# A change to a kernel

A Trainium2 kernel in Tile. Each change is traced through the code before it is run; then its result is given, and at the end why.

## The inputs

From the reference program:

~~~python
D_MODEL = 1024
BATCH = 1
SEQ = 512
DEPTH = 1
HEAD_DIM = 64
MOBA_HEADS = 8
MOBA_BLOCK = 256
MOBA_TOPK = 3
DSA_HEADS = 8
DSA_MAX_TOPK = 256
IDX_HEADS = 8
IDX_DIM = 64
N_GROUPS = 4
EXPERTS_PER_GROUP = 8
N_EXPERTS = N_GROUPS * EXPERTS_PER_GROUP
EXPERT_TOPK = 2
EXPERT_FF = 512
DISPATCH_BLOCK = 256
Q_CHUNK = 128
ROPE_THETA = 10000.0
RMS_EPS = 1e-6
NEG = -1e30
MOBA_WIDTH = MOBA_HEADS * HEAD_DIM
DSA_WIDTH = DSA_HEADS * HEAD_DIM
IDX_SCALE = (IDX_HEADS * IDX_DIM) ** -0.5
IN_SIZES = (MOBA_WIDTH,) * 3 + (DSA_WIDTH,) * 3 + (IDX_HEADS * IDX_DIM, IDX_DIM, IDX_HEADS, D_MODEL, D_MODEL)
IN_COLS = sum(IN_SIZES)
SPLIT_POINTS = tuple(int(v) for v in np.cumsum(IN_SIZES)[:-1])
kernel_name = "hybrid_moba_dsa_hier_moe_block"
_drawn_inputs = setup_inputs
def setup_inputs(seed: int = 0) -> dict:
    key = jax.random.key(seed)
    ks = jax.random.split(key, 16)
    nrm = jax.random.normal
    f32 = jnp.float32
    return {
        "x": nrm(ks[0], (BATCH, SEQ, D_MODEL), f32),
        "g_mix": 1.0 + 0.02 * nrm(ks[1], (DEPTH, D_MODEL), f32),
        "w_in": nrm(ks[2], (DEPTH, D_MODEL, IN_COLS), f32) * D_MODEL ** -0.5,
        "w_proj_a": nrm(ks[3], (DEPTH, MOBA_WIDTH, D_MODEL), f32) * MOBA_WIDTH ** -0.5,
        "w_proj_b": nrm(ks[4], (DEPTH, DSA_WIDTH, D_MODEL), f32) * DSA_WIDTH ** -0.5,
        "w_out": nrm(ks[5], (DEPTH, D_MODEL, D_MODEL), f32) * D_MODEL ** -0.5,
        "g_ffn": 1.0 + 0.02 * nrm(ks[6], (DEPTH, D_MODEL), f32),
        "w_group": nrm(ks[7], (DEPTH, D_MODEL, N_GROUPS), f32) * D_MODEL ** -0.5,
        "b_group": 0.01 * nrm(ks[8], (DEPTH, N_GROUPS), f32),
        "w_expert": nrm(ks[9], (DEPTH, D_MODEL, N_EXPERTS), f32) * D_MODEL ** -0.5,
        "b_expert": 0.01 * nrm(ks[10], (DEPTH, N_EXPERTS), f32),
        "w1": nrm(ks[11], (DEPTH, N_EXPERTS, D_MODEL, EXPERT_FF), f32) * D_MODEL ** -0.5,
        "w3": nrm(ks[12], (DEPTH, N_EXPERTS, D_MODEL, EXPERT_FF), f32) * D_MODEL ** -0.5,
        "w2": nrm(ks[13], (DEPTH, N_EXPERTS, EXPERT_FF, D_MODEL), f32) * EXPERT_FF ** -0.5,
        "g_final": 1.0 + 0.02 * nrm(ks[14], (D_MODEL,), f32),
    }
def setup_inputs(seed=0):
    import zlib
    import numpy as np
    out = dict(_drawn_inputs(seed))
    spreads = {}
    factors = {'g_mix': 2.706, 'b_group': 15.181, 'b_expert': 14.289, 'g_final': 8.255, 'g_ffn': 4.466}
    for name, (base, spread) in spreads.items():
        noise = np.random.default_rng([zlib.crc32(name.encode()), seed]).standard_normal(out[name].shape)
        drawn = base * np.exp(spread * noise) if base else spread * noise
        out[name] = __import__('jax').numpy.asarray(drawn.astype(out[name].dtype))
    for name, factor in factors.items():
        out[name] = (out[name] * factor).astype(out[name].dtype)
    return out
~~~

## The kernel

This version passes the check below. Parts that the changes do not touch are left out, as marked.

~~~python
import math
from contextlib import ExitStack
import numpy as np
import concourse.bass as bass
import concourse.tile as tile
from concourse import mybir
from concourse._compat import with_exitstack
F32 = mybir.dt.float32
F32R = mybir.dt.float32r
BF16 = mybir.dt.bfloat16
F16 = mybir.dt.float16
I32 = mybir.dt.int32
# ... lines 13 to 15 left out
AX = mybir.AxisListType
PSUM = bass.MemoryType.PSUM
P = 128
T = 512
D = 1024
NT = T // P
NK = D // P
DH = 64
NH = 8
TOPK = 128
NE = 32
NG = 4
# ... lines 28 to 34 stand in the diff
DROP = -3e38
# ... lines 36 to 42 stand in the diff
    def put(name, a):
        first = sum(p.shape[1] for p in parts)
        C_COLS[name] = (first, a.shape[1])
        parts.append(a.astype(np.float32))
    p = np.arange(P)[:, None]
    c = np.arange(P)[None, :]
    put("ident", (p == c) * 1.0)
    put("ones", np.ones((P, P)))
    put("slot", np.broadcast_to(np.arange(CAP)[None, :] - BIGPOS, (P, CAP)))
    put("iota", np.broadcast_to(np.arange(NE)[None, :], (P, NE)))
    put("tri", (p < c) * 1.0)
    return np.concatenate(parts, 1)
def _rope_block():
    inv = np.power(np.float32(10000.0), -np.arange(0, DH, 2, dtype=np.float32) / np.float32(DH))
    ang = np.arange(T, dtype=np.float32)[None, :] * inv.astype(np.float32)[:, None]
    cs = np.tile(np.repeat(np.cos(ang), 2, 0), (2, 1))
    sn = np.tile(np.stack([-np.sin(ang), np.sin(ang)], 1).reshape(DH, T), (2, 1))
    mask = np.zeros((P, T), np.float32)
    mask[:, T - P:] = np.where(np.arange(P)[None, :] <= np.arange(P)[:, None], 0.0, NEG)
    return np.stack([cs, sn, mask], 1).astype(np.float32)
CONST = _const_block()
ROPE = _rope_block()
# ... lines 65 to 67 left out
        "ga": 3656, "gb": 4680}
PAIRS = np.arange(DH).reshape(2, DH // 2).T.reshape(-1)
def _chunk_cols(name):
    base, n = BASE[name[:2]], int(name[2:])
    if name[0] in "qk":
        return (base + DH * (4 * n + np.arange(4))[:, None] + PAIRS[None, :]).reshape(-1)
    return base + CW * n + np.arange(CW)
PRIO = 500
# ... lines 76 to 82 stand in the diff
    def add(self, pool, n, prefix):
        self.idle += [(pool, f"{prefix}{i}") for i in range(n)]
    def get(self, shape, dtype, name):
        assert self.idle, name
        assert math.prod(shape[1:]) * mybir.dt.size(dtype) <= 8192, (name, shape)
        place = self.idle.pop(0)
        self.count += 1
        t = place[0].tile(shape, dtype, tag=place[1], name=f"{name}_{self.count}")
        self.held[id(t)] = (place, t)
        return t
    def free(self, *tiles):
# ... lines 94 to 101 stand in the diff
    sm = ctx.enter_context(tc.tile_pool(name="sm", bufs=2))
    big = ctx.enter_context(tc.tile_pool(name="big", bufs=1))
    pm = ctx.enter_context(tc.tile_pool(name="pm", bufs=3, space=PSUM))
    pa = ctx.enter_context(tc.tile_pool(name="pa", bufs=2, space=PSUM))
    pt_ = ctx.enter_context(tc.tile_pool(name="pt_", bufs=2, space=PSUM))
    pb = ctx.enter_context(tc.tile_pool(name="pb", bufs=1, space=PSUM))
    S = Slots()
    S.add(big, N_SLOTS, "s")
    first_half = ExitStack()
    wp, t2r = [first_half.enter_context(tc.tile_pool(name=n, bufs=1, side="right")) for n in ("wp", "t2r")]
    upto_heads = ExitStack()
    c1, t2p = [upto_heads.enter_context(tc.tile_pool(name=n, bufs=1)) for n in ("c1", "t2p")]
    temps = {"r": (t2r, 8), "e": (t2p, 4), "p": (t2p, 3)}
    def t2(shape, dtype=F32, name="t2", tag="r"):
        return temps[tag][0].tile(shape, dtype, tag=tag, name=name, bufs=temps[tag][1])
    def small(shape, name, dtype=F32):
        return sm.tile(shape, dtype, tag=name, name=name)
    def bank(name="mm"):
        return pm.tile([P, 512], F32, tag="mm", name=name)
    def split(hi, lo, raw, eng):
        act.copy(hi, raw)
        eng.tensor_tensor(lo, raw, hi.bitcast(F32), ALU.subtract)
    def halves_of(hi, lo, src, place=None):
        n = hi.shape[2]
        for a in range(0, NK, 4):
            raw = wp.tile([P, 4, n], F32, tag="raw", name="raw", bufs=N_RAW) if place is None else place[:, a:a + 4]
            sp.dma_start(out=raw, in_=src[:, a:a + 4])
            split(hi[:, a:a + 4], lo[:, a:a + 4], raw, pool if a else dve)
            yield
    def w_pair(n=CW):
        return [wp.tile([P, NK, n], F32R, tag=name, name=name, bufs=2) for name in ("wh", "wl")]
    def load_split(src, pair=None, place=None):
        hi, lo = pair or w_pair()
        for _ in halves_of(hi, lo, src, place):
            pass
        return hi, lo
    def load_w_out(n, place=None):
        return load_split(w_out[n], [S.get([P, NK, CW], F32R, h) for h in ("woh", "wol")], place)
    xg = cp.tile([P, NK], F32, name="xg")
    sp.dma_start(out=xg, in_=g_mix)
    raws = [S.get([P, NK, n], F32, "raw") for n in (P, CW)]
    wki = w_pair(P)
    load_ki = halves_of(*wki, w_ki, raws[0])
    xraw = [S.get([P, 4, T], F32, "xraw") for _ in range(2)]
    xh = [S.get([P, 4, T], F32R, "xh") for _ in range(2)]
    xl = [S.get([P, 4, T], F32R, "xl") for _ in range(2)]
# ... lines 148 to 153 left out
        sp.dma_start(out=r, in_=xT[:, k])
        act.activation(h, r, AF.Copy, scale=xg[:, k:k + 1])
# ... lines 156 to 160 left out
    cb = cp.tile([P, C_COLS["tri"][0]], F32, name="cb")
    sp.dma_start(out=cb, in_=const[:, :cb.shape[1]])
# ... lines 163 to 165 left out
    ident, ones = cst("ident"), cst("ones")
# ... lines 167 to 174 left out
    junk = S.get([P, 2, D], F32, "junk")
    for t in range(NT):
        xt = xtok[t // 2][:, t % 2]
        sp.dma_start(out=xt, in_=x[t * P:(t + 1) * P])
        act.activation(junk[:, t % 2], xt, AF.Square, accum_out=ssq[:, t:t + 1])
    sp.dma_start(out=rc, in_=rope)
# ... lines 181 to 186 left out
    def proj_T(w, col, ps, ks=range(NK)):
        hi, lo = w
# ... lines 189 to 209 left out
    def rope_of(ps, rows=P):
# ... lines 211 to 220 left out
        w, ps = chunk(name), []
# ... lines 222 to 233 left out
    def k_stack(name, ps):
        br, n = name[1], int(name[2])
# ... lines 236 to 238 left out
        ks = K[name[1:]] = S.get([P, 4, T], F32R, name)
# ... lines 240 to 249 left out
    def v_proj(name):
        v = V[name[1]] = S.get([P, NT, 512], F32, name)
        for n in range(2):
            hi, lo = chunk(f"{name}{n}")
            for t in range(NT):
                ps = bank()[:, :CW]
                sl = slice(t * P, (t + 1) * P)
# ... lines 257 to 263 left out
    Q, K, V = {}, {}, {}
# ... lines 265 to 270 left out
    ps_k = [pa.tile([P, 512], F32, tag="sc", name="ps_k") for _ in range(2)]
    run(proj_T(w_k0, 0, ps_k[0]))
    rps = pt_.tile([P, 512], F32, tag="tr", name="rps")
# ... lines 274 to 294 left out
    def idx_scores():
# ... lines 296 to 300 left out
        for heads, i in [(range(h, h + 4), i) for h in (0, 4) for i in range(1, NT)]:
            n = (i + 1) * P
            sc = bias_b[i]
# ... lines 304 to 315 left out
    def topk(i):
        sc = bias_b[i]
        for _ in range(TOPK // 8):
# ... lines 319 to 327 left out
    def attend(quad, work):
        br, n4 = quad[0], int(quad[1])
        qs, ks, klo, v = Q[quad], K[quad], K[br], V[br]
        bias_of = causal if br == "a" else sparse
        oh, ol = oT[br]
# ... lines 333 to 341 left out
                ps = pa.tile([P, 512], F32, tag="sc", name="ps")
# ... lines 343 to 352 left out
        def transposes(pr, i):
            n = (i + 1) * P
            pts[pr, i] = []
            for e in es.pop((pr, i)):
                tr = pt_.tile([P, 512], F32, tag="tr", name="tr")
# ... lines 358 to 362 left out
        def values(pr, i):
            if i == 0:
                ops[pr] = pb.tile([P, 512], F32, tag="o", name="ops")
# ... lines 366 to 387 left out
    def gate(w, b):
        ps = bank()
# ... lines 390 to 392 left out
        act.activation(g, g, AF.Tanh, scale=0.5)
# ... lines 394 to 401 left out
    def branch_out(wo, br, b):
        oh, ol = oT[br]
        py = bank()
# ... lines 405 to 431 left out
    def together(g1, g2, share):
        owed = 0.0
        for c in g1:
            yield c
            owed += share
            while owed >= 1:
                owed -= 1
                c = next(g2, None)
                if c is not None:
                    yield c
        yield from g2
    def pair_of_outputs():
        return S.get([P, 4, T], F32R, "oh"), S.get([P, 4, T], F32R, "ol")
    def others():
        yield from qk("qi0")
        yield from together(qk("qi1", "qa1", "ka1"), idx_scores(), RATIO)
        yield "a1"
        yield from v_proj("vb")
        yield from qk("qb0", "kb0")
        yield "b0"
        yield from merge_a()
        S.free(*oT["a"])
        yield from qk("qb1", "kb1")
        yield "b1"
        yield from gates_b()
        yield "end"
# ... lines 458 to 463 left out
    S.free(K["a"], V["a"])
# ... lines 465 to 469 left out
    x2 = []
    def x2t(t):
        return x2[t // 2][:, t % 2]
    for t in range(NT):
        if t % 2 == 0:
            x2.append(S.get([P, 2, D], F32, "x2"))
        sp.dma_start(out=x2t(t), in_=x[t * P:(t + 1) * P])
    run_to(work, "b1")
    attend("b1", work)
    run_to(work, "end")
# ... lines 480 to 524 stand in the diff
            ws.append(load_w_out(2))
            raw3 = wp.tile([P, NK, CW], F32, tag="wh", name="raw3", bufs=2)
            sp.dma_start(out=raw3, in_=w_out[3])
            fetch(len(S.idle))
        for b in range(2):
            c = 2 * n + b
            g, py = gb[c], None
            gen = branch_out(wo, "b", b)
# ... lines 533 to 537 left out
            dve.scalar_tensor_tensor(g, g, 1.0, py, ALU.add, ALU.mult)
            m = ma[c // 4][:, c % 4]
            dve.tensor_tensor(m, m, g, ALU.add)
            for t in range(NT):
                mv, h, l = m[:, t * P:(t + 1) * P], mt[t][:, 0, c], mt[t][:, 1, c]
                act.activation(h, mv, AF.Copy, scale=0.5)
                dve.scalar_tensor_tensor(l, mv, 0.5, h.bitcast(F32), ALU.mult, ALU.subtract)
    S.free(*oT["b"], *ma)
    ws.append([S.get([P, NK, CW], F32R, h) for h in ("woh", "wol")])
    for a in range(0, NK, 4):
        hi, lo = [w[:, a:a + 4] for w in ws[3]]
        split(hi, lo, raw3[:, a:a + 4], pool if a else dve)
# ... lines 550 to 556 stand in the diff
    wr = t2([P, NK, NL], name="wr", tag="silu")
    misc = t2([P, 5 * P], name="misc", tag="xs")
    tri = misc[:, 0:P]
    sp.dma_start(out=tri, in_=const[:, C_COLS["tri"][0]:])
    sp.dma_start(out=wr, in_=w_r)
    for k in range(NK):
        dve.tensor_scalar(wr[:, k], wr[:, k], gfk[:, k:k + 1], 1.0 / H2, ALU.mult, ALU.mult)
    def x2_chunk(n, t, between={}):
        hi, lo = ws[n]
        ps = bank()[:, :CW]
        for k in range(NK):
            for f, *args in between.get(k, ()):
                f(*args)
            a = mt[t][:, 0, k]
            pe.matmul(ps, a, hi[:, k], start=k == 0, stop=False)
            pe.matmul(ps, a, lo[:, k], start=False, stop=False)
            pe.matmul(ps, mt[t][:, 1, k], hi[:, k], start=False, stop=k == NK - 1)
        o = x2t(t)[:, n * CW:(n + 1) * CW]
        dve.tensor_tensor(o, ps, o, ALU.add)
# ... lines 576 to 584 stand in the diff
    ssp, pre = cp.tile([P, NT, 4], F32, name="ssp"), cp.tile([P, NT], F32, name="pre")
    zero = t2([P, NT * NL], name="zero", tag="gsel")
    dve.memset(zero, 0.0)
    pe.matmul(lps[:, :NT * NL], ident, zero, start=True, stop=False, skip_group_check=True)
    seq = [(n, t) for n in range(2) for t in range(NT)] + [(n, t) for t in range(NT) for n in (2, 3)]
    xts = {}
    def turn(n, t):
        xc = x2t(t)[:, n * CW:(n + 1) * CW]
        tr = pa.tile([P, 512], F32, tag="sc", name="xtr")
        for k in range(2):
            pe.transpose(tr[:, k * P:(k + 1) * P], xc[:, k * P:(k + 1) * P], ident)
        a = P + 2 * P * (seq.index((n, t)) % 2)
        xs = xts[n, t] = misc[:, a:a + 2 * P].rearrange("p (k q) -> p k q", k=2)
        act.copy(xs, tr[:, :CW].rearrange("p (k q) -> p k q", k=2))
        junk = t2([P, CW], name="junk", tag="gsel")
        act.activation(junk, xc, AF.Square, accum_out=ssp[:, t, n:n + 1])
        if n == 2:
            dve.tensor_reduce(pre[:, t:t + 1], ssp[:, t, 0:3], AX.X, ALU.add)
            dve.tensor_scalar(pre[:, t:t + 1], pre[:, t:t + 1], 1.0 / (D * H2 * H2), EPS / (H2 * H2), ALU.mult, ALU.add)
        if n == 3:
            r = rs2[:, t:t + 1]
            dve.scalar_tensor_tensor(r, ssp[:, t, 3:4], 1.0 / (D * H2 * H2), pre[:, t:t + 1], ALU.mult, ALU.add)
            pool.tensor_tensor(r, r, half[:, 0:1], ALU.pow)
    def logits(n, t):
        xs = xts.pop((n, t))
        for k in range(2):
            pe.matmul(lps[:, t * NL:(t + 1) * NL], xs[:, k], wr[:, 2 * n + k], start=False, stop=n + k == 4,
                      skip_group_check=True)
    routes = {}
    def route(t):
        lg = small([P, NL], "lg")
        dve.scalar_tensor_tensor(lg, lps[:, t * NL:(t + 1) * NL], rs2[:, t:t + 1], br, ALU.mult, ALU.add)
        gv, gi = small([P, 8], "gv"), small([P, 8], "gi", U32)
        dve.max(gv, lg[:, :8])
        dve.max_index(gi, gv, lg[:, :8])
        pen = small([P, NG], "pen")
        dve.tensor_scalar(pen, iota[:, :NG], gi[:, 0:1], NEG, ALU.not_equal, ALU.mult)
        el = lg[:, 8:]
        eg = el.rearrange("p (g e) -> p g e", g=NG)
        dve.tensor_tensor(eg, eg, pen.unsqueeze(2).to_broadcast([P, NG, EPG]), ALU.add)
        ev_, ei = small([P, 8], "ev"), small([P, 8], "ei", U32)
        dve.max(ev_, el)
# ... lines 627 to 643 stand in the diff
        dve.tensor_scalar(d4, lg[:, :NG], gv[:, 0:1], None, ALU.subtract)
        act.activation(d4, d4, AF.Exp, accum_out=gs)
        e2 = small([P, 1], "e2")
        dve.tensor_tensor(e2, ev_[:, 1:2], ev_[:, 0:1], ALU.subtract)
        act.activation(e2, e2, AF.Exp)
        g1, g2 = small([P, 1], "g1"), small([P, 1], "g2")
        dve.scalar_tensor_tensor(g1, e2, 1.0, gs, ALU.add, ALU.mult)
        dve.reciprocal(g1, g1)
        dve.tensor_tensor(g2, g1, e2, ALU.mult)
        ef = small([P, 1], "ef")
        dve.tensor_copy(ef, ei[:, 1:2])
# ... lines 655 to 691 stand in the diff
            fetch(len(S.idle))
        if (n, t) == seq[-1]:
            in_order.enter_context(tc.manual_schedule(engines={mybir.EngineType.PE, mybir.EngineType.DVE}))
            x2_chunk(n, t, {3: [(turn, n - 1, t)], 6: [(logits, n - 1, t)]})
        else:
            x2_chunk(n, t)
        if n < 2 and t == NT - 1:
            S.free(*ws[n])
            fetch(2 - n)
        if n == 3:
            S.free(mt[t])
            if t % 2 == 0:
                fetch(1)
        if (n, t) not in seq[-2:]:
            turn(n, t)
            logits(n, t)
            if n == 3:
                route(t)
                place(t)
                gates(t)
                h2_parts(t)
        if n == 2 and t == NT - 1:
# ... lines 714 to 951 stand in the diff
    def pk(a, nk):
        return np.ascontiguousarray(a.reshape(nk, P, -1).transpose(1, 0, 2))
# ... lines 954 to 959 stand in the diff
        "w_ch": np.stack([pk(w_in[:, _chunk_cols(n)], NK) for n in CHUNKS]),
# ... lines 961 to 973 stand in the diff
    import concourse.tile as _tile
    from concourse import mybir as _mybir
    from concourse.bass_utils import run_bass_kernel_spmd as _run
    nc = _bacc.Bacc("TRN2", target_bir_lowering=False, num_devices=1)
    laid = host_layout(inputs)
    arrays, args = {}, []
    for name in ORDER:
        a = laid[name]
        arrays[f"in_{name}_dram"] = a
        args.append(nc.dram_tensor(f"in_{name}_dram", a.shape, _mybir.dt.from_np(a.dtype), kind="ExternalInput").ap())
    args.append(nc.dram_tensor("out_0_dram", (T, D), F32, kind="ExternalOutput").ap())
    with _tile.TileContext(nc, schedule_with_timeline_sim=True) as tc:
        layer_kernel(tc, *args)
    r = _run(nc, [arrays], core_ids=[0])
    return r.results[0]["out_0_dram"].reshape(1, T, D)
~~~

## The check

Each version is built for the chip and then run in the instruction-level simulator with its race detector on. The run must end, and the outputs must be finite and agree with the reference within bounds. A version can fail by a data race, a semaphore race, a deadlock, NaN or inf, wrong values, a read of memory that it has not written, or a refusal by the build. The simulator fills memory that was never written with NaN and refuses most reads of bytes that still belong to an earlier tile. Tile gives a tile its slot at its first write; tiles of one tag take their slots in the order in which the code first writes them, while other ready work may be reordered; a deadlock over slots is found when the kernel is built.

## Change 1, to the kernel above

~~~diff
--- before.py
+++ after.py
@@ -28,7 +28,10 @@
 EPG = 8
 NL = 40
 FF = 512
-CAP = 64
+CAP = 32
+QE = 4
+NQ = NE // QE
+PIECES = 24
 CW = 256
 EPS = 1e-6
 NEG = -1e30
@@ -36,7 +39,6 @@
 BIGPOS = 1048576.0
 IDX_SCALE = (8 * 64) ** -0.5
 H2 = 1024.0
-LAST_COLS = ((0, 512), (512, 768), (768, 1024))
 C_COLS = {}
 def _const_block():
     parts = []
@@ -76,7 +78,7 @@
 SHARE = {"a0": (9.1, 4.4), "a1": (10.2, 3.4), "b0": (15.8, 6.3), "b1": (5, 3.7)}
 RATIO = 0.55
 N_RAW = 3
-N_SLOTS, N_LEFT, N_RIGHT = 14, 3, 7
+N_SLOTS, N_LEFT, N_RIGHT = 14, 3, 4
 class Slots:
     def __init__(self):
         self.idle, self.held, self.count = [], {}, 0
@@ -94,8 +96,8 @@
         for t in tiles:
             self.idle.append(self.held.pop(id(t))[0])
 @with_exitstack
-def layer_kernel(ctx: ExitStack, tc: tile.TileContext, xT, x, w_ki, w_ch, w_ab, w_out, g_mix, g_ffn8, g_ffnk, g_fin, w_r, b_r,
-                 w1, w3, w2, const, rope, out):
+def layer_kernel(ctx: ExitStack, tc: tile.TileContext, xT, x, w_ki, w_ch, w_ab, w_out, g_mix, g_ffnk, g_fin, w_r, b_r,
+                 w_e, const, rope, out):
     nc = tc.nc
     pe, act, dve, pool, sp = nc.tensor, nc.scalar, nc.vector, nc.gpsimd, nc.sync
     cp = ctx.enter_context(tc.tile_pool(name="cp", bufs=1))
@@ -480,45 +482,31 @@
     S.free(K["b"], V["b"], *xh, *xl)
     upto_heads.close()
     S.add(ctx.enter_context(tc.tile_pool(name="more0", bufs=1, reuse_waits="tile")), N_LEFT, "m0")
-    def halves():
-        for e in range(0, NE, 2):
-            for m in range(3):
-                for part in range(len(LAST_COLS) if m == 2 and e == NE - 2 else 2):
-                    for s in range(2):
-                        yield e + s, m, part
-    todo = list(halves())
-    gfn = []
-    have = {}
-    def load_half(dst, src, part, by_columns=False):
-        if by_columns:
-            c0, c1 = LAST_COLS[part]
-            src = src.rearrange("(p k) f -> p k f", p=P)[:, :, c0:c1]
-            sp.dma_start(out=dst[:, :4 * (c1 - c0)].rearrange("p (k f) -> p k f", k=4), in_=src)
-        else:
-            src = src.rearrange("(p k) f -> p (k f)", p=P)
-            sp.dma_start(out=dst, in_=src[:, part * 2048:(part + 1) * 2048])
+    todo = [(q, i) for q in range(NQ) for i in range(PIECES)]
+    gfn, have, kept = [], {}, [2]
     def fetch(n):
         for _ in range(n):
-            if not todo or len(S.idle) < 2 and len(todo) == 6 or not S.idle:
+            if not todo or len(S.idle) <= kept[0] * (todo[0][0] == NQ - 1):
                 return
-            e, m, part = todo.pop(0)
-            if (e, m, part) == (NE - 2, 2, 0):
+            if todo[0] == (NQ - 1, PIECES - 4) and not gfn:
                 gfn.append(S.get([P, D], F32, "gfn"))
                 sp.dma_start(out=gfn[0], in_=g_fin)
-            t = S.get([P, 2048], F32, "we")
-            load_half(t, (w1, w3, w2)[m][e], part, m == 2 and e >= NE - 2)
-            have[e, m, part] = t
-    def spend(e, m, part):
-        S.free(have.pop((e, m, part)))
+                if not S.idle:
+                    return
+            q, i = todo.pop(0)
+            have[q, i] = S.get([P, QE * FF], F32, "we")
+            sp.dma_start(out=have[q, i], in_=w_e[q, i])
+    def spend(q, i):
+        S.free(have.pop((q, i)))
         fetch(1)
     mt = [S.get([P, 2, NK, P], F32R, "mt") for _ in range(NT)]
     ws = [load_w_out(n) for n in range(2)]
     br = cp.tile([P, NL], F32, name="br")
     gfk = cp.tile([P, NK], F32, name="gfk")
     gf8 = cp.tile([P, NK], F32, name="gf8")
-    for dst, src in ((br, b_r), (gfk, g_ffnk), (gf8, g_ffn8)):
+    for dst, src in ((br, b_r), (gfk, g_ffnk)):
         sp.dma_start(out=dst, in_=src)
-    dve.tensor_scalar(gf8, gf8, 1.0 / H2, None, ALU.mult)
+    dve.tensor_scalar(gf8, gfk, 1.0 / H2, None, ALU.mult)
     for n in range(4):
         wo = wbs[n] if n < 2 else branch_w(1, n)
         if n == 3:
@@ -550,7 +538,7 @@
     in_order.close()
     first_half.close()
     tb = ctx.enter_context(tc.tile_pool(name="tb", bufs=1, side="right", reuse_waits="tile"))
-    temps.update({n: (tb, b) for n, b in (("sel", 1), ("gsel", 1), ("selT", 1), ("silu", 1), ("xs", 1))})
+    temps.update({n: (tb, b) for n, b in (("sel", 1), ("gsel", 1), ("selT", 1), ("silu", 2), ("hT", 2), ("xs", 1), ("y", 3))})
     S.add(ctx.enter_context(tc.tile_pool(name="more1", bufs=1, side="right", reuse_waits="tile")), N_RIGHT, "m1")
     ordered = ExitStack()
     ordered.enter_context(tc.manual_schedule(engines={mybir.EngineType.SP}))
@@ -576,9 +564,8 @@
     E = {}
     G = cp.tile([P, NT, NE], F32, name="G")
     pos = cp.tile([P, NT, NE], F32, name="pos")
-    ecum = cp.tile([P, NE], F32, name="ecum")
+    ecum = cp.tile([P, 2, NE], F32, name="ecum")
     rs2 = cp.tile([P, NT], F32, name="rs2")
-    dve.memset(ecum, 0.0)
     iota = cst("iota")
     h2 = []
     lps = pb.tile([P, 512], F32, tag="o", name="lps")
@@ -627,17 +614,18 @@
         dve.max_index(ei, ev_, el)
         o1 = small([P, NE], "o1")
         dve.tensor_scalar(o1, iota, ei[:, 0:1], None, ALU.is_equal)
-        E[t] = small([P, NE], "E")
+        E[t] = sm.tile([P, NE], F32, tag=f"E{t % 2}", name="E")
         dve.scalar_tensor_tensor(E[t], iota, ei[:, 1:2], o1, ALU.is_equal, ALU.add)
         routes[t] = lg, gv, ev_, ei, o1
     def place(t):
         pps = pt_.tile([P, 512], F32, tag="tr", name="pps")
-        pe.matmul(pps[:, :NE], tri, E[t], start=True, stop=t == 0)
-        if t > 0:
-            pe.matmul(pps[:, :NE], ones, ecum, start=False, stop=True)
+        pe.matmul(pps[:, :NE], tri, E[t], start=True, stop=t % 2 == 0)
+        if t % 2:
+            pe.matmul(pps[:, :NE], ones, E[t - 1], start=False, stop=True)
         dve.scalar_tensor_tensor(pos[:, t], E[t], -BIGPOS, pps[:, :NE], ALU.mult, ALU.add)
         one_hot(sel[:, t:t + 1], 0, t, 1)
-        dve.tensor_tensor(ecum, ecum, E[t], ALU.add)
+        if t % 2:
+            dve.tensor_tensor(ecum[:, t // 2], E[t - 1], E[t], ALU.add)
     def gates(t):
         lg, gv, ev_, ei, o1 = routes.pop(t)
         d4, gs = small([P, NG], "d4"), small([P, 1], "gs")
@@ -655,37 +643,37 @@
         dve.tensor_scalar(G[:, t], iota, ef, g2, ALU.is_equal, ALU.mult)
         dve.scalar_tensor_tensor(G[:, t], o1, g1, G[:, t], ALU.mult, ALU.add)
     def h2_parts(t):
-        hv = x2t(t).rearrange("p (q k) -> p q k", k=NK)
-        ho, lo = [h2[t // 2][:, t % 2, part].rearrange("p k q -> p q k") for part in range(2)]
-        for a in (0, 64):
-            q, r = slice(a, a + 64), rs2[:, t:t + 1]
+        hv = x2t(t).rearrange("p (k q) -> p k q", k=NK)
+        ho, lo = [h2[t // 2][:, t % 2, part] for part in range(2)]
+        for a in (0, 4):
+            q, r = slice(a, a + 4), rs2[:, t:t + 1]
             act.activation(ho[:, q], hv[:, q], AF.Copy, scale=r)
             if a and t >= NT - 2:
                 dve.scalar_tensor_tensor(lo[:, q], hv[:, q], r, ho[:, q], ALU.mult, ALU.subtract)
             else:
-                f = t2([P, 64, NK], name="f", tag="selT")
+                f = t2([P, 4, P], name="f", tag="selT")
                 act.activation(f, hv[:, q], AF.Copy, scale=r)
                 pool.tensor_tensor(lo[:, q], f, ho[:, q], ALU.subtract)
     fetch(len(S.idle))
     slot = cst("slot")
-    def one_hot(dst, e, t0, nt):
-        dve.tensor_tensor(dst, slot.unsqueeze(1).unsqueeze(1).to_broadcast([P, nt, 2, CAP]),
-                          pos[:, t0:t0 + nt, e:e + 2].unsqueeze(3).to_broadcast([P, nt, 2, CAP]), ALU.is_equal)
-    def gather_block(ps, sel, width, t, ks):
+    def one_hot(dst, e, t0, nt, pos=pos):
+        dve.tensor_tensor(dst, slot.unsqueeze(1).unsqueeze(1).to_broadcast([P, nt, QE, CAP]),
+                          pos[:, t0:t0 + nt, e:e + QE].unsqueeze(3).to_broadcast([P, nt, QE, CAP]), ALU.is_equal)
+    def gather_block(ps, sel, t, ks):
+        sv = sel[:, t].rearrange("p e s -> p (e s)")
         for b, k in enumerate(ks):
-            o = ps[:, b * width:(b + 1) * width]
-            pe.matmul(o, h2[t // 2][:, t % 2, 0, k], sel, start=t + b == 0, stop=False, skip_group_check=True)
-            pe.matmul(o, h2[t // 2][:, t % 2, 1, k], sel, start=False, stop=t == NT - 1, skip_group_check=True)
-    def gather(xs, sel):
-        w = xs.shape[2]
-        per = 512 // w
-        for a in range(0, NK, per):
-            ps = bank("gps")
-            for t in range(NT):
-                gather_block(ps, sel[:, t], w, t, range(a, a + per))
-            dve.tensor_tensor(xs[:, a:a + per], ps.rearrange("p (k s) -> p k s", k=per),
-                              gf8[:, a:a + per].unsqueeze(2).to_broadcast([P, per, w]), ALU.mult)
-    sel = t2([P, NT, 2, CAP], F16, name="sel", tag="sel")
+            o = ps[:, b * P:(b + 1) * P]
+            pe.matmul(o, h2[t // 2][:, t % 2, 0, k], sv, start=t % 2 + b == 0, stop=False, skip_group_check=True)
+            pe.matmul(o, h2[t // 2][:, t % 2, 1, k], sv, start=False, stop=t % 2 == 1, skip_group_check=True)
+    def scale_out(xs, ps, h, a):
+        dve.tensor_tensor(xs[:, a:a + 4, h], ps.rearrange("p (k s) -> p k s", k=4),
+                          gf8[:, a:a + 4].unsqueeze(2).to_broadcast([P, 4, P]), ALU.mult)
+    def gather(xs, sel, h, a):
+        ps = bank("gps")
+        for t in (2 * h, 2 * h + 1):
+            gather_block(ps, sel, t, range(a, a + 4))
+        scale_out(xs, ps, h, a)
+    sel = t2([P, NT, QE, CAP], F16, name="sel", tag="sel")
     for n, t in seq:
         if n == 2 and t % 2 == 0:
             h2.append(S.get([P, 2, 2, NK, P], F16, "h2"))
@@ -714,238 +702,210 @@
             S.free(*ws[2])
             fetch(2)
     S.free(*ws[3])
-    pair0 = [bank("gps") for _ in range(2)]
-    def gather_pair0(t):
+    xs = t2([P, NK, 2, P], name="xs", tag="xs")
+    def up(m, k, hs, ps, xs, w):
+        for h in hs:
+            for e in range(QE):
+                pe.matmul(ps[h][CAP * e:CAP * (e + 1)], xs[:, k, h, CAP * e:CAP * (e + 1)], w[:, e * FF:(e + 1) * FF],
+                          start=k == 0, stop=k == NK - 1)
+    def down(k, ys, hT, w):
+        for h in range(2):
+            for e in range(QE):
+                pe.matmul(ys[h][CAP * e:CAP * (e + 1)], hT[h][:, k, CAP * e:CAP * (e + 1)], w[:, e * FF:(e + 1) * FF],
+                          start=k == 0, stop=k == 3)
+    def two(pool_, tag, name):
+        return [pool_.tile([P, 512], F32, tag=tag, name=name) for _ in range(2)]
+    def transposed(gsel):
+        tr = bank("gtr")
+        for t in range(NT):
+            pe.transpose(tr[:, t * P:(t + 1) * P], gsel[:, t], ident)
+        selT = t2([P, T], F32R, name="selT", tag="selT")
+        gate = small([P, 2], "gate")
+        dve.tensor_scalar(selT, tr, 0.0, None, ALU.not_equal)
+        dve.tensor_reduce(gate, tr.rearrange("p (h t) -> p h t", h=2), AX.X, ALU.max)
+        return selT, gate
+    def gated(sel, G):
+        gsel = t2([P, NT, QE, CAP], name="gsel", tag="gsel")
         for a in range(2):
-            gather_block(pair0[a], sel[:, t].rearrange("p e s -> p (e s)"), P, t, range(4 * a, 4 * a + 4))
-    def keep_warm(n):
-        ps = pa.tile([P, 512], F32, tag="sc", name="idle")
-        for _ in range(n):
-            pe.matmul(ps, h2[0][:, 0, 0, 0], h2[0][:, 0, 0, 0:4], start=True, stop=True)
-    gather_pair0(0)
+            dve.tensor_tensor(gsel[:, 2 * a:2 * a + 2], sel[:, 2 * a:2 * a + 2],
+                              G[:, 2 * a:2 * a + 2].unsqueeze(3).to_broadcast([P, 2, QE, CAP]), ALU.mult)
+        return transposed(gsel.rearrange("p t e s -> p t (e s)"))
+    def silu_of(h1):
+        out = []
+        for h in range(2):
+            out.append(t2([P, FF], name="silu", tag="silu"))
+            act.activation(out[h], h1[h], AF.Silu)
+        return out
+    def hidden(a, h3, gate):
+        for h in range(2):
+            dve.scalar_tensor_tensor(a[h], a[h], gate[:, h:h + 1], h3[h], ALU.mult, ALU.mult)
+    def hidden_T(a, h):
+        tr = bank("htr")
+        for k in range(4):
+            pe.transpose(tr[:, k * P:(k + 1) * P], a[h][:, k * P:(k + 1) * P], ident)
+        hT = t2([P, 4, P], name="hT", tag="hT")
+        act.copy(hT, tr.rearrange("p (k s) -> p k s", k=4))
+        return hT
+    def parts_of(ys):
+        out = []
+        for h in range(2):
+            y = t2([P, 2, 512], F32R, name="y", tag="y")
+            split(y[:, 0], y[:, 1], ys[h], dve)
+            out.append(y)
+        return out
+    def combine(selT, y, c, t):
+        ps = bank("cps")
+        sl = selT[:, t * P:(t + 1) * P]
+        pe.matmul(ps, sl, y[t // 2][:, 0], start=True, stop=False)
+        pe.matmul(ps, sl, y[t // 2][:, 1], start=False, stop=True)
+        o = x2t(t)[:, c * 512:(c + 1) * 512]
+        dve.tensor_tensor(o, ps, o, ALU.add)
+    def rest_of_tokens():
+        own = t2([P, 1024], name="own", tag="y")
+        n = NT * NE
+        pe_, ge_, tmp = [own[:, a * n:(a + 1) * n].rearrange("p (t e) -> p t e", t=NT) for a in range(3)]
+        sel = own[:, 3 * n:3 * n + NT * P // 2].bitcast(F16).rearrange("p (t e s) -> p t e s", t=NT, e=QE)
+        xs = S.get([P, NK, 2, P], F32, "xsr")
+        dve.tensor_copy(pe_, pos)
+        dve.tensor_copy(ge_, G)
+        with tc.For_i(0, NQ, 1) as qv:
+            def weights(i):
+                w = S.get([P, QE * FF], F32, "wf")
+                sp.dma_start(out=w, in_=w_e[bass.ds(qv, 1), i].rearrange("q p c -> p (q c)"))
+                return w
+            for r in range(1, 2 * P // CAP):
+                dve.tensor_scalar(pe_[:, :, :QE], pe_[:, :, :QE], float(CAP), None, ALU.subtract)
+                one_hot(sel, 0, 0, NT, pe_)
+                for h in range(2):
+                    for a in (0, 4):
+                        gather(xs, sel, h, a)
+                selT, gate = gated(sel, ge_[:, :, :QE])
+                hs = []
+                for m in range(2):
+                    hs.append(two(pa, "sc", "h1") if m == 0 else two(pt_, "tr", "h3"))
+                    for k in range(NK):
+                        w = weights(NK * m + k)
+                        up(m, k, range(2), hs[m], xs, w)
+                        S.free(w)
+                a = silu_of(hs[0])
+                hidden(a, hs[1], gate)
+                hT = [hidden_T(a, h) for h in range(2)]
+                for c in range(2):
+                    ys = two(pa, "sc", "y0") if c == 0 else two(pt_, "tr", "y1")
+                    for k in range(4):
+                        w = weights(2 * NK + 4 * c + k)
+                        down(k, ys, hT, w)
+                        S.free(w)
+                    y = parts_of(ys)
+                    for t in range(NT):
+                        combine(selT, y, c, t)
+            for v in (pe_, ge_):
+                dve.tensor_copy(tmp[:, :, :NE - QE], v[:, :, QE:])
+                dve.tensor_copy(v[:, :, :NE - QE], tmp[:, :, :NE - QE])
+        S.free(xs)
+    def use(q, i, f, *args):
+        f(*args, have[q, i])
+        spend(q, i)
+    for a in (0, 4):
+        gather(xs, sel, 0, a)
     turn(3, NT - 1)
-    gather_pair0(1)
     logits(3, NT - 1)
     route(NT - 1)
-    gather_pair0(2)
-    keep_warm(5)
-    h2_parts(NT - 1)
-    place(NT - 1)
-    gather_pair0(3)
+    h1 = two(pa, "sc", "h1")
+    for k in range(NK):
+        up(0, k, (0,), h1, xs, have[0, k])
+        if k == 5:
+            h2_parts(NT - 1)
+            place(NT - 1)
+    for a in (0, 4):
+        gather(xs, sel, 1, a)
     in_order.close()
     gates(NT - 1)
     fetch(len(S.idle))
-    xs = t2([P, NK, P], name="xs", tag="xs")
-    for k in range(NK):
-        o = pair0[k // 4][:, k % 4 * P:(k % 4 + 1) * P]
-        if k % 2:
-            dve.tensor_scalar(xs[:, k], o, gf8[:, k:k + 1], None, ALU.mult)
-        else:
-            act.activation(xs[:, k], o, AF.Copy, scale=gf8[:, k:k + 1])
     cps = pt_.tile([P, 512], F32, tag="tr", name="cps")
-    pe.matmul(cps[:, :NE], ones, ecum, start=True, stop=True)
+    pe.matmul(cps[:, :2 * NE], ones, ecum.rearrange("p h e -> p (h e)"), start=True, stop=True)
     cmax = cp.tile([P, 1], F32, name="cmax")
-    dve.tensor_reduce(cmax, cps[:, :NE], AX.X, ALU.max)
+    dve.tensor_reduce(cmax, cps[:, :2 * NE], AX.X, ALU.max)
     cint = cp.tile([P, 1], I32, name="cint")
     dve.tensor_copy(cint, cmax)
-    def mlp_up(m, xs, weights, spent, ne=2):
-        ps = pa.tile([P, 512], F32, tag="sc", name=f"h{m}")
-        for part in range(2):
-            for k in range(4):
-                for s in range(ne):
-                    pe.matmul(ps[CAP * s:CAP * s + CAP], xs[:, 4 * part + k, CAP * s:CAP * s + CAP],
-                              weights(s, m, part)[:, k * FF:(k + 1) * FF], start=part + k == 0, stop=part + k == 4)
-            for s in range(ne):
-                spent(s, m, part)
-        return ps
-    def hidden(h1, h3, gate, rows):
-        a = t2([P, FF], name="silu", tag="silu")
-        act.activation(a[:rows], h1[:rows], AF.Silu)
-        dve.scalar_tensor_tensor(a[:rows], a[:rows], gate[:rows], h3[:rows], ALU.mult, ALU.mult)
-        return a
-    def hidden_T(a, rows):
-        tr = pt_.tile([P, 512], F32, tag="tr", name="htr")
-        av = a.rearrange("s (p k) -> s p k", k=4)
-        for k in range(4):
-            pe.transpose(tr[:, k * rows:(k + 1) * rows], av[:rows, :, k], ident[:rows, :rows])
-        hT = t2([P, 4, rows], name="hT", tag="silu")
-        act.copy(hT, tr[:, :4 * rows].rearrange("p (k s) -> p k s", k=4))
-        return hT
-    def mlp_down(hT, weights, spent, ne=2):
-        ys = [pa.tile([P, 512], F32, tag="sc", name=f"y{hf}") for hf in range(2)]
-        for part in range(2):
-            for hf in range(2):
-                for k in range(2):
-                    for s in range(ne):
-                        c = k * D + hf * 512
-                        pe.matmul(ys[hf][CAP * s:CAP * s + CAP], hT[:, 2 * part + k, CAP * s:CAP * s + CAP],
-                                  weights(s, 2, part)[:, c:c + 512], start=part + k == 0, stop=part + k == 2)
-            for s in range(ne):
-                spent(s, 2, part)
-        return ys
-    def combine_block(selT, y, c0, c1, t):
-        ps = bank("cps")[:, :c1 - c0]
-        sl = selT[:, t * P:(t + 1) * P]
-        if len(y) == 1:
-            pe.matmul(ps, sl.bitcast(F32), y[0], start=True, stop=True)
-        else:
-            pe.matmul(ps, sl, y[0], start=True, stop=False)
-            pe.matmul(ps, sl, y[1], start=False, stop=True)
-        o = x2t(t)[:, c0:c1]
-        dve.tensor_tensor(o, ps, o, ALU.add)
-    def parts_of(ys, rows):
-        for n in range(4):
-            y = t2([P, 2, CW], F32R, name="y", tag=("gsel", "silu")[n % 2])
-            split(y[:rows, 0], y[:rows, 1], ys[n // 2][:rows, n % 2 * CW:(n % 2 + 1) * CW], dve)
-            yield n, y[:rows]
-    def combine(selT, n, y):
-        for a in range(2):
-            ps = bank("cps")
-            for b in range(2):
-                t, o = 2 * a + b, ps[:, b * CW:(b + 1) * CW]
-                sl = selT[:, t * P:(t + 1) * P]
-                pe.matmul(o, sl, y[:, 0], start=b == 0, stop=False, skip_group_check=True)
-                pe.matmul(o, sl, y[:, 1], start=False, stop=b == 1, skip_group_check=True)
-            o = x2[a][:, :, n * CW:(n + 1) * CW]
-            dve.tensor_tensor(o, ps.rearrange("p (t c) -> p t c", t=2), o, ALU.add)
-    def transposed(gsel, width):
-        tr = pt_.tile([P, 512], F32, tag="tr", name="gtr")
-        for t in range(NT):
-            pe.transpose(tr[:width, t * P:(t + 1) * P], gsel[:, t], ident)
-        selT = t2([P, T], F32R, name="selT", tag="selT")
-        gate = small([P, 1], "gate")
-        dve.tensor_scalar(selT[:width], tr[:width], 0.0, None, ALU.not_equal)
-        dve.tensor_reduce(gate[:width], tr[:width], AX.X, ALU.max)
-        return selT[:width], gate
-    def rest_of_tokens():
-        own = S.get([P, 2048], F32, "own")
-        ecur, pe_, ge_, oh = [own[:, a:a + n] for a, n in ((0, 1), (8, NT), (16, NT), (32, NE))]
-        tmp = own[:, 64:64 + NT * NE].rearrange("p (t e) -> p t e", t=NT)
-        xs = own[:, 512:1024].rearrange("p (k s) -> p k s", k=NK)
-        sel = own[:, 1024:1024 + NT * CAP // 2].bitcast(F16).rearrange("p (t s) -> p t s", t=NT)
-        dve.memset(ecur, 0.0)
-        with tc.For_i(0, NE, 1) as ev:
-            dve.tensor_scalar(oh, iota, ecur, None, ALU.is_equal)
-            ohb = oh.unsqueeze(1).to_broadcast([P, NT, NE])
-            dve.tensor_tensor(tmp, pos, ohb, ALU.mult)
-            dve.tensor_reduce(pe_, tmp, AX.X, ALU.add)
-            dve.tensor_tensor(tmp, G, ohb, ALU.mult)
-            dve.tensor_reduce(ge_, tmp, AX.X, ALU.add)
-            dve.tensor_scalar(ecur, ecur, 1.0, None, ALU.add)
-            wt = {}
-            def weights(s, m, part):
-                if (m, part) not in wt:
-                    wt[m, part] = S.get([P, 2048], F32, "wf")
-                    src = (w1, w3, w2)[m].rearrange("e (p k) f -> e p (k f)", p=P)
-                    sp.dma_start(out=wt[m, part], in_=src[bass.ds(ev, 1), :, part * 2048:(part + 1) * 2048].rearrange(
-                        "e p c -> p (e c)"))
-                return wt[m, part]
-            def spent(s, m, part):
-                S.free(wt.pop((m, part)))
-            for r in range(1, T // CAP):
-                dve.tensor_scalar(pe_, pe_, float(CAP), None, ALU.subtract)
-                dve.tensor_tensor(sel, slot.unsqueeze(1).to_broadcast([P, NT, CAP]),
-                                  pe_.unsqueeze(2).to_broadcast([P, NT, CAP]), ALU.is_equal)
-                gather(xs, sel)
-                gsel = t2([P, NT, CAP], name="fgsel", tag="gsel")
-                dve.tensor_tensor(gsel, sel, ge_.unsqueeze(2).to_broadcast([P, NT, CAP]), ALU.mult)
-                selT, gate = transposed(gsel, CAP)
-                hT = hidden_T(hidden(*[mlp_up(m, xs, weights, spent, 1) for m in range(2)], gate, CAP), CAP)
-                for n, y in parts_of(mlp_down(hT, weights, spent, 1), CAP):
-                    combine(selT, n, y)
-        S.free(own)
-    def scale_out(xs, ps, a):
-        dve.tensor_tensor(xs[:, a:a + 4], ps.rearrange("p (k s) -> p k s", k=4),
-                          gf8[:, a:a + 4].unsqueeze(2).to_broadcast([P, 4, P]), ALU.mult)
-    last = NE // 2 - 1
+    last = NQ - 1
     in_order.enter_context(tc.manual_schedule(engines={mybir.EngineType.PE}))
-    for pr in range(last + 1):
-        e0 = 2 * pr
-        if pr == last:
+    waiting = []
+    for q in range(NQ):
+        if q == last:
+            for f in waiting:
+                f()
+            waiting = []
             in_order.close()
             ordered.close()
             rv = nc.values_load(cint[0:1, 0:1], min_val=0, max_val=T)
             with tc.If(rv > CAP):
                 rest_of_tokens()
-        def weights(s, m, part):
-            return have[e0 + s, m, part]
-        def spent(s, m, part):
-            spend(e0 + s, m, part)
-        gsel = t2([P, NT, 2, CAP], name="gsel", tag="gsel")
-        for a in range(2):
-            dve.tensor_tensor(gsel[:, 2 * a:2 * a + 2], sel[:, 2 * a:2 * a + 2],
-                              G[:, 2 * a:2 * a + 2, e0:e0 + 2].unsqueeze(3).to_broadcast([P, 2, 2, CAP]), ALU.mult)
-        h1 = mlp_up(0, xs, weights, spent)
-        selT, gate = transposed(gsel.rearrange("p t e s -> p t (e s)"), P)
-        h3 = mlp_up(1, xs, weights, spent)
-        hid = hidden(h1, h3, gate, P)
-        if pr == last:
-            hT = hidden_T(hid, P)
+            kept[0] = 0
+            fetch(len(S.idle))
+        if q > 0:
+            h1 = two(pa, "sc", "h1")
+        for k in range(NK):
+            use(q, k, up, 0, k, (1,) if q == 0 else range(2), h1, xs)
+            if k and waiting:
+                waiting.pop(0)()
+        for f in waiting:
+            f()
+        a = silu_of(h1)
+        selT, gate = gated(sel, G[:, :, QE * q:QE * (q + 1)])
+        h3 = two(pt_, "tr", "h3")
+        for k in range(NK):
+            use(q, NK + k, up, 1, k, range(2), h3, xs)
+        hidden(a, h3, gate)
+        if q < last:
+            sel = t2([P, NT, QE, CAP], F16, name="sel", tag="sel")
+            for t in range(0, NT, 2):
+                one_hot(sel[:, t:t + 2], QE * (q + 1), t, 2)
+            xs = t2([P, NK, 2, P], name="xs", tag="xs")
+            for b in (0, 4):
+                gather(xs, sel, 0, b)
+        hT = [hidden_T(a, h) for h in range(2)]
+        if q < last:
+            for b in (0, 4):
+                gather(xs, sel, 1, b)
+        ys = two(pa, "sc", "y0")
+        for k in range(4):
+            use(q, 2 * NK + k, down, k, ys, hT)
+        y = parts_of(ys)
+        if q == last:
             break
-        sel = t2([P, NT, 2, CAP], F16, name="sel", tag="sel")
-        for t in range(0, NT, 2):
-            one_hot(sel[:, t:t + 2], e0 + 2, t, 2)
-        sv = sel.rearrange("p t e s -> p t (e s)")
-        xs = t2([P, NK, P], name="xs", tag="xs")
-        gps = bank("gps"), pb.tile([P, 512], F32, tag="o", name="gps")
-        for t in range(NT):
-            gather_block(gps[0], sv[:, t], P, t, range(4))
-        scale_out(xs, gps[0], 0)
-        hT = hidden_T(hid, P)
-        for t in range(2):
-            gather_block(gps[1], sv[:, t], P, t, range(4, 8))
-        for n, y in parts_of(mlp_down(hT, weights, spent), P):
-            combine(selT, n, y)
-            if n < 2:
-                gather_block(gps[1], sv[:, 2 + n], P, 2 + n, range(4, 8))
-        scale_out(xs, gps[1], 4)
-    fc = LAST_COLS[0][1]
-    half_sum, mid_sum, last_sum = [[ssp[:, t, n:n + 1] for t in range(NT)] for n in range(3)]
+        ys = two(pt_, "tr", "y1")
+        for k in range(4):
+            use(q, 2 * NK + 4 + k, down, k, ys, hT)
+            if k:
+                combine(selT, y, 0, k - 1)
+        combine(selT, y, 0, NT - 1)
+        y = parts_of(ys)
+        waiting = [lambda t=t, y=y, selT=selT: combine(selT, y, 1, t) for t in range(NT)]
     fo = [S.get([P, D], F32, "fo") for _ in range(NT)]
-    ys = [pool_.tile([P, 512], F32, tag=tag, name="y") for pool_, tag in ((pa, "sc"), (pa, "sc"), (pb, "o"))]
-    for part, (c0, c1) in enumerate(LAST_COLS):
-        w = c1 - c0
-        ps = ys[part][:, :w]
-        for k in range(4):
-            for s in range(2):
-                pe.matmul(ps[CAP * s:CAP * s + CAP], hT[:, k, CAP * s:CAP * s + CAP],
-                          weights(s, 2, part)[:, k * w:(k + 1) * w], start=k == 0, stop=k == 3)
-        for s in range(2):
-            spent(s, 2, part)
-    y = []
-    for part, (c0, c1) in enumerate(LAST_COLS):
-        if part == 2:
-            yf = S.get([P, c1 - c0], F32, "yl")
-            act.copy(yf, ys[part][:, :c1 - c0])
-            y.append([yf])
-            continue
-        pair = S.get([P, 2, c1 - c0], F32R, "yl")
-        split(pair[:, 0], pair[:, 1], ys[part][:, :c1 - c0], dve)
-        y.append([pair[:, 0], pair[:, 1]])
-    def last_block(part, t):
-        c0, c1 = LAST_COLS[part]
-        xt = x2t(t)[:, c0:c1]
-        combine_block(selT, y[part], c0, c1, t)
+    def squares(t, c):
         junk = t2([P, 512], name="junk", tag="gsel")
-        sums = (half_sum, mid_sum, last_sum)[part][t]
-        act.activation(junk[:, :c1 - c0], xt, AF.Square, scale=D ** -0.5, accum_out=sums)
-        if part == 0:
-            dve.tensor_scalar(sums, sums, EPS, None, ALU.add)
-            pool.tensor_tensor(fo[t][:, c0:c1], xt, gfn[0][:, c0:c1], ALU.mult)
-        if part == 1:
-            dve.tensor_tensor(half_sum[t], sums, half_sum[t], ALU.add)
-    for part in range(2):
-        for t in range(NT):
-            last_block(part, t)
+        act.activation(junk, x2t(t)[:, c * 512:(c + 1) * 512], AF.Square, scale=D ** -0.5, accum_out=ssp[:, t, c:c + 1])
+    def first_half(t):
+        combine(selT, y, 0, t)
+        squares(t, 0)
+        dve.tensor_scalar(ssp[:, t, 0:1], ssp[:, t, 0:1], EPS, None, ALU.add)
+        pool.tensor_tensor(fo[t][:, :512], x2t(t)[:, :512], gfn[0][:, :512], ALU.mult)
+    ys = two(pt_, "tr", "y1")
+    for k in range(4):
+        use(q, 2 * NK + 4 + k, down, k, ys, hT)
+        first_half(k)
+    y = parts_of(ys)
     for t in range(NT):
-        last_block(2, t)
+        combine(selT, y, 1, t)
+        squares(t, 1)
         r = small([P, 1], "fin")
-        pool.tensor_tensor(r, last_sum[t], half_sum[t], ALU.add)
+        pool.tensor_tensor(r, ssp[:, t, 1:2], ssp[:, t, 0:1], ALU.add)
         pool.tensor_tensor(r, r, half[:, 0:1], ALU.pow)
-        act.activation(fo[t][:, :fc], fo[t][:, :fc], AF.Copy, scale=r)
-        sp.dma_start(out=out[t * P:(t + 1) * P, :fc], in_=fo[t][:, :fc])
-        dve.scalar_tensor_tensor(fo[t][:, fc:], x2t(t)[:, fc:], r, gfn[0][:, fc:], ALU.mult, ALU.mult)
-        sp.dma_start(out=out[t * P:(t + 1) * P, fc:], in_=fo[t][:, fc:])
+        act.activation(fo[t][:, :512], fo[t][:, :512], AF.Copy, scale=r)
+        sp.dma_start(out=out[t * P:(t + 1) * P, :512], in_=fo[t][:, :512])
+        dve.scalar_tensor_tensor(fo[t][:, 512:], x2t(t)[:, 512:], r, gfn[0][:, 512:], ALU.mult, ALU.mult)
+        sp.dma_start(out=out[t * P:(t + 1) * P, 512:], in_=fo[t][:, 512:])
 def host_layout(inputs):
     f = {k: np.asarray(v) for k, v in inputs.items()}
     w_in = f["w_in"][0]
@@ -954,6 +914,10 @@
     ki = np.zeros((D, P), np.float32)
     ki[:, :DH] = w_in[:, BASE["ki"] + PAIRS]
     ki[:, DH:DH + NH] = w_in[:, BASE["wi"]:BASE["wi"] + NH]
+    w_e = np.empty((NQ, PIECES, P, QE, FF), np.float32)
+    for m, n in enumerate(("w1", "w3")):
+        w_e[:, NK * m:NK * (m + 1)] = f[n][0].reshape(NQ, QE, NK, P, FF).transpose(0, 2, 3, 1, 4)
+    w_e[:, 2 * NK:] = f["w2"][0].reshape(NQ, QE, 4, P, 2, 512).transpose(0, 4, 2, 3, 1, 5).reshape(NQ, NK, P, QE, FF)
     ab = np.stack([np.stack([pk(f[n][0][:, c * CW:(c + 1) * CW], 4) for c in range(4)]) for n in ("w_proj_a", "w_proj_b")])
     return {
         "xT": pk(f["x"][0].T, NK), "x": f["x"][0], "w_ki": pk(ki, NK),
@@ -961,13 +925,13 @@
         "w_ab": ab, "w_out": np.stack([pk(f["w_out"][0][:, c * CW:(c + 1) * CW], NK) for c in range(4)]),
         "g_mix": np.ascontiguousarray(f["g_mix"][0].reshape(NK, P).T),
         "g_ffnk": np.ascontiguousarray(f["g_ffn"][0].reshape(NK, P).T),
-        "g_ffn8": f["g_ffn"][0].reshape(P, NK).copy(), "g_fin": np.broadcast_to(f["g_final"], (P, D)).copy(),
+        "g_fin": np.broadcast_to(f["g_final"], (P, D)).copy(),
         "w_r": pk(np.concatenate([f["w_group"][0], np.zeros((D, 4), np.float32), f["w_expert"][0]], 1), NK),
         "b_r": np.broadcast_to(np.concatenate([f["b_group"][0], np.full(4, NEG, np.float32), f["b_expert"][0]]),
                                (P, NL)).copy(),
-        "w1": f["w1"][0], "w3": f["w3"][0], "w2": f["w2"][0], "const": CONST, "rope": ROPE,
+        "w_e": w_e.reshape(NQ, PIECES, P, QE * FF), "const": CONST, "rope": ROPE,
     }
-ORDER = ["xT", "x", "w_ki", "w_ch", "w_ab", "w_out", "g_mix", "g_ffn8", "g_ffnk", "g_fin", "w_r", "b_r", "w1", "w3", "w2", "const",
+ORDER = ["xT", "x", "w_ki", "w_ch", "w_ab", "w_out", "g_mix", "g_ffnk", "g_fin", "w_r", "b_r", "w_e", "const",
          "rope"]
 def kernel(**inputs):
     import concourse.bacc as _bacc
~~~

### Trace

1. Hunks in order.
- Constants: `CAP` 64→32, new `QE = 4`, `NQ = 8`, `PIECES = 24`. `LAST_COLS` goes. `N_RIGHT` 7→4.
- Signature: `w1, w3, w2, g_ffn8` are replaced by `w_e`.
- `fetch`/`spend`: keys become `(q, i)`, one 8192-byte slot per piece. `kept` holds slots back for the last quad. `gf8` is made from `gfk`.
- `temps`: `silu` 2, `hT` 2, `y` 3 buffers. `xs` stays at 1.
- `ecum` becomes `[P, 2, NE]`, and `E` uses tags `E0`/`E1`.
- `place` ranks within a half of 256 tokens.
- `h2_parts` uses `(k q)` order. `gather` works on one half and a four-chunk bank, and ends in `scale_out`.
- Tail: `xs` is `[P, NK, 2, P]`, with quads of four experts, new up/down/combine, a new overflow loop and a new finish.
- Host: `w_e` is packed, and `ORDER` is changed to match.

2. Do the names and layouts agree? `w_e[q, NK*m+k]` holds, per partition p, experts e by FF for row 128k+p. `xs[:, k, h]` holds feature 128k+p, because `hv` is now `"p (k q)"`, and `gf8` comes from `g_ffnk`, in the same order. `w2` pieces are indexed `16 + 4*c + k` on both sides, and `hT[:, k]` holds hidden units 128k+p. `ORDER` lists `g_ffnk, g_fin, w_r, b_r, w_e, const, rope`, as the signature does. The layouts agree.

3. Space on the right side. The old `tb` is sel 1024 + gsel 2048 + selT 2048 + silu 2048 + xs 4096 = 11264 bytes. The new one is 1024 + 2048 + 2048 + 4096 + 4096 + 8192 + 12288 = 33792, a growth of 22528. Three slots fewer give back 3 × 8192 = 24576. `ecum` and `E` add a few hundred bytes, and `slot` in `cb` shrinks by 128. The net is a decrease.

4. Slots in the middle section. Before the loop, `fetch(len(S.idle))` empties the list. At (0,3), two are freed and two fetched. At (1,3), two are freed and one fetched, so one is left for `h2` at (2,0). At (3,0), one is freed and one fetched. At (3,1), one is freed and none fetched, so one is left for the second `h2` at (2,2). No assertion trips there.

5. PSUM in `up`. Outputs start at partitions 0, 32, 64 and 96, with K = 128 and 512 fp32 columns, which is one bank. Each `start=k == 0` clears only its bank × 32-partition quadrant; the Trainium skill (PSUM page) measures the zero region that way. The four experts' groups sit in different quadrants, so none clears another. In `gather_block`, `start` is true only for the first write of the bank (t even, b = 0). Later column groups find clear bits and overwrite.

6. The moved first write of `xs`. The pool tag `"xs"` in `tb` has one buffer. Who else holds it? `misc = t2([P, 5 * P], name="misc", tag="xs")`, and `tri = misc[:, 0:P]`. It is loaded by `sp.dma_start(out=tri, ...)`, then used by `turn` (`xs = xts[n, t] = misc[:, a:a + 2 * P]`), by `logits` (reads it) and by `place` (`pe.matmul(pps[:, :NE], tri, E[t], ...)`). So `misc` occupies the only `"xs"` slot until its last accessor is done.

7. When is its last accessor? After the `seq` loop, (3,3) is still outstanding: `if (n, t) not in seq[-2:]` skips `turn`, `route` and `place` there. They come in the tail, in this order:
- `xs = t2([P, NK, 2, P], name="xs", tag="xs")` (takes no slot yet);
- `for a in (0, 4): gather(xs, sel, 0, a)`, whose `scale_out` is `dve.tensor_tensor(xs[:, a:a + 4, h], ...)`, the first write of `xs`;
- `turn(3, NT - 1)`, which writes `misc` through `act.copy`;
- `logits(3, NT - 1)`, which reads `misc`;
- `up(0, k, (0,), h1, xs, have[0, k])` for k = 0..5, reading `xs`;
- after k = 5, `h2_parts` and `place(NT - 1)`, which reads `tri` in `misc`.

8. Before the change, `gather_pair0` left its result in PSUM banks `pair0`. The `xs` tile of that tag was written only after `place(NT - 1)`, `in_order.close()` and `gates(NT - 1)`. The old first write therefore followed every access of `misc`.

9. Could the slot be taken early? `scale_out` for a = 0 is the first write of the new `xs`, so it needs the one `"xs"` slot, which is free only after every accessor of `misc`. Could the scheduler put `turn`, `logits` and `place` ahead of that write? At (3,3) the code runs `in_order.enter_context(tc.manual_schedule(engines={PE, DVE}))`, and the close comes only after the second `gather`. On PE the written order is: gather of half 0, the `turn` transposes, `logits`, `up` k = 0..5, then `tri` in `place`.

10. The cycle, by hand:
- the DVE write of `xs[:, 0:4, 0]` waits for the release of `misc`;
- that release waits for the `pps` matmul in `place(3)`, which reads `tri`;
- that matmul sits on PE behind `up(0, 0, ...)`, which reads `xs[:, 0, 0, 0:32]`;
- that read waits for the DVE write.

A second cycle closes through DVE alone: `E[3]`, an operand of the same matmul, is written by DVE in `route(3)`, which stands behind `scale_out` in DVE's fixed order. Even with PE free, the release could not come.

11. Is there an escape by a second buffer? The update reads `("xs", 1)`, and `t2` passes `bufs=temps[tag][1]`, so it is 1. Does `tri` exist elsewhere? `cb` holds only columns up to `C_COLS["tri"][0]`, and `tri` is bound to `misc` alone. Nothing printed rebinds either name.

12. Remaining places, briefly.
- `first_half` is redefined as a function only after `first_half.close()` has run.
- For q = 0, `h1[1]` is first written in the main loop, with `xs` half 1 gathered beforehand.
- `h3` and `y1` share `pt_`'s two banks, and `hidden` reads `h3` before `y1` begins.
- The three `y` buffers serve pairs of halves, with the older ones drained by `combine`.
- In the overflow branch, `kept[0] = 2` leaves room for `xsr` and `wf`.

These are not pursued further, since the build meets step 10 first.

13. Weighing. The single-slot cycle of step 10 depends on no data and no timing: the fixed PE and DVE orders force it on every schedule. It concerns slot allocation, so it should be found while the kernel is being built, before any value is computed. No refusal on space or operands showed up ahead of it. The forecast is a deadlock over the `"xs"` slot between `misc` and the new `xs`.

Verdict before the run: it deadlocks (chance of passing: 3 in 100).

### Result

The version deadlocked.

~~~text
DeadlockException: Deadlock detected!
Tile sel_4910 (needed by I-4911, InstTensorTensor from kernel.py::660) is waiting for a slot of tag 'sel' (without tag= or offset=, a tile's tag is its name) of pool 'tb' (bufs=1); all of that tag's slots are held by sel_3881.
Tile xs_4585 (needed by I-4603, InstTensorTensor from kernel.py::669) is waiting for a slot of tag 'xs' (without tag= or offset=, a tile's tag is its name) of pool 'tb' (bufs=1); all of that tag's slots are held by misc_3848.
Tile we_66_4766 (needed by I-4767, InstDMACopy from kernel.py::498) is waiting for a slot of tag 'm02' of pool 'more0' (bufs=1); all of that tag's slots are held by we_45_3782.
If the tiles on a line above must be live at the same time, raise bufs= for their tag or give some of them another tag.
  line 949, in kernel: with _tile.TileContext(nc, schedule_with_timeline_sim=True) as tc:
~~~

## Trying a fix

Step 10 found this: xs_4585 at line 669 is the `scale_out` write, and misc_3848 holds the only `xs` slot. The waits of sel_4910 and we_66_4766 follow from it. `misc` needs another slot; tag `y` has three, each large enough and first needed after `place(NT - 1)`.

~~~diff
--- before.py
+++ after.py
@@ -544,5 +544,5 @@
     ordered.enter_context(tc.manual_schedule(engines={mybir.EngineType.SP}))
     wr = t2([P, NK, NL], name="wr", tag="silu")
-    misc = t2([P, 5 * P], name="misc", tag="xs")
+    misc = t2([P, 5 * P], name="misc", tag="y")
     tri = misc[:, 0:P]
     sp.dma_start(out=tri, in_=const[:, C_COLS["tri"][0]:])
~~~

The first `xs` write finds its slot empty, so both cycles open. `misc` takes 2560 bytes of a 4096-byte `y` slot, so no space is added. Its last reader precedes the first `parts_of` on PE, and two `y` slots remain meanwhile. `wr` under `silu` is also released in time. The remaining risk is a fault in the quad loop or the overflow branch that the deadlock hid. Chance of passing: 77 in 100.

The patched version passed the check.

The run confirms that the one-line move cures the fault, and that the `sel` and `we` waits went with it. The patched version was not run on a chip. It gives up no part of the change: a `y` slot stays occupied only while none is needed. "precedes the first `parts_of` on PE" is inexact: `parts_of` runs on ACT and DVE, after PE's `down` matmuls. A tag of its own for `misc` would cost 2560 bytes more.

## Why change 1 failed

The message shows that the first write of `xs` found the only slot of its tag held by `misc`. The code supplies the rest: the fixed engine orders leave the scheduler no way to bring the holder's last reader forward. Before the change, the old `gather_pair0(0)` at this place wrote only PSUM, and `xs` was written after `place(NT - 1)`.

On a chip. The build stops while the instructions are being ordered, so no program exists and nothing reaches a chip.

The trace in hindsight. The forecast was right. Step 10 decided it, prepared by steps 6, 7 and 9, and these hold.

The trace did not foresee the `sel` and `we` waits, which follow from the same stop. It named no second fault, and the patched version showed none. Its pass settles the doubts on space, the `h2` slots and the shared `pt_` and `y` buffers as far as this check goes.

To carry over. When a change moves a tile's first write earlier under a manual engine order, list the tiles sharing its tag and check that no access of the one holding the slot stands behind that write, or behind a reader of it, on any fixed-order engine, or waits for an instruction that does.
